# A change to a kernel

A Trainium2 kernel in raw Bass for eight cores. Each change is traced through the code before it is run; then its result is given, and at the end why.

## The inputs

From the reference program:

~~~python
D_MODEL = 1024
BATCH = 8
SEQ = 2048
DEPTH = 2
HEAD_DIM = 64
CONV_CH = D_MODEL // 4
LRU_WIDTH = D_MODEL // 4
LRU_HEADS = LRU_WIDTH // HEAD_DIM
ATT_WIDTH = D_MODEL // 2
ATT_HEADS = ATT_WIDTH // HEAD_DIM
D_MIX = CONV_CH + LRU_WIDTH + ATT_WIDTH
D_IN_PROJ = 2 * CONV_CH + 2 * LRU_WIDTH + 3 * ATT_WIDTH
IN_SPLITS = (CONV_CH, 2 * CONV_CH, 2 * CONV_CH + LRU_WIDTH, 2 * CONV_CH + 2 * LRU_WIDTH,
             2 * CONV_CH + 2 * LRU_WIDTH + ATT_WIDTH, 2 * CONV_CH + 2 * LRU_WIDTH + 2 * ATT_WIDTH)
CONV_KERNEL = 31
LRU_CONV_KERNEL = 4
LRU_C = 8.0
DILATED_PATTERNS = ((128, 1), (512, 4), (2048, 16))
ROPE_THETA = 10000.0
N_MEM = 256
MEM_HEADS = 4
MEM_HEAD_DIM = D_MODEL // MEM_HEADS
D_FF = 2816
FFN_CONV_KERNEL = 3
EPS = 1e-6
def setup_inputs(seed: int = 0) -> dict:
    key = jax.random.key(seed)
    ks = iter(jax.random.split(key, 40))
    L = DEPTH
    f32 = jnp.float32
    def nrm(shape, fan_in):
        return jax.random.normal(next(ks), shape, f32) * (fan_in ** -0.5)
    def gain(shape):
        return 1.0 + 0.05 * jax.random.normal(next(ks), shape, f32)
    def bias(shape):
        return 0.02 * jax.random.normal(next(ks), shape, f32)
    x = jax.random.normal(next(ks), (BATCH, SEQ, D_MODEL), f32)
    mem = jax.random.normal(next(ks), (BATCH, N_MEM, D_MODEL), f32)
    u = jax.random.uniform(next(ks), (L, LRU_WIDTH), f32, 0.9, 0.999)
    a0 = u ** (1.0 / LRU_C)
    lru_lambda = jnp.log(a0) - jnp.log1p(-a0)
    blk = LRU_WIDTH // LRU_HEADS
    return {
        "x": x,
        "mem": mem,
        "g_mix_pre": gain((L, D_MODEL)),
        "w_in": nrm((L, D_MODEL, D_IN_PROJ), D_MODEL),
        "conv_w": nrm((L, CONV_KERNEL, CONV_CH), CONV_KERNEL),
        "conv_b": bias((L, CONV_CH)),
        "conv_ln_g": gain((L, CONV_CH)),
        "conv_ln_b": bias((L, CONV_CH)),
        "lru_conv_w": nrm((L, LRU_CONV_KERNEL, LRU_WIDTH), LRU_CONV_KERNEL),
        "lru_conv_b": bias((L, LRU_WIDTH)),
        "lru_w_a": nrm((L, LRU_HEADS, blk, blk), blk),
        "lru_b_a": bias((L, LRU_WIDTH)),
        "lru_w_i": nrm((L, LRU_HEADS, blk, blk), blk),
        "lru_b_i": bias((L, LRU_WIDTH)),
        "lru_lambda": lru_lambda,
        "w_out": nrm((L, D_MIX, D_MODEL), D_MIX),
        "g_mix_post": gain((L, D_MODEL)),
        "g_mem_pre": gain((L, D_MODEL)),
        "g_mem_kv": gain((L, D_MODEL)),
        "w_mem_q": nrm((L, D_MODEL, D_MODEL), D_MODEL),
        "w_mem_kv": nrm((L, D_MODEL, 2 * D_MODEL), D_MODEL),
        "w_mem_o": nrm((L, D_MODEL, D_MODEL), D_MODEL),
        "g_mem_post": gain((L, D_MODEL)),
        "g_ffn_pre": gain((L, D_MODEL)),
        "w_up": nrm((L, D_MODEL, 2 * D_FF), D_MODEL),
        "ffn_conv_w": nrm((L, FFN_CONV_KERNEL, 2 * D_FF), FFN_CONV_KERNEL),
        "ffn_conv_b": bias((L, 2 * D_FF)),
        "w_down": nrm((L, D_FF, D_MODEL), D_FF),
        "g_ffn_post": gain((L, D_MODEL)),
    }
~~~

## The kernel

This version passes the check below. Parts that the changes do not touch are left out, as marked.

~~~python
import contextlib
import numpy as np
import concourse.bass as bass
import concourse.mybir as mybir
from concourse.bass_utils import run_bass_kernel_spmd
F32 = mybir.dt.float32
BF16 = mybir.dt.bfloat16
AF = mybir.ActivationFunctionType
ALU = mybir.AluOpType
S = 2048
D = 1024
NL = 2
TB = 512
NTB = 4
NMEM = 256
DFF = 2816
NGC = 22
HT = 1024
EPS = 1e-6
NCORES = 8
# ... lines 21 to 27 stand in the diff
    _o += _w
# ... lines 29 to 35 stand in the diff
def tbs(tb):
    return slice(tb * TB, (tb + 1) * TB)
def hts(h):
    return slice(h * HT, (h + 1) * HT)
class Book:
    def __init__(self, handles, past):
# ... lines 42 to 47 left out
    def hit(self, sem, *events, by=1):
        self.count[sem] += by
        for e in events:
            self.spot[e] = (sem, self.count[sem])
        return self.handles[sem], by
    def due(self, engine, *events):
        args = []
        for e in events:
            if self.past is None:
                continue
            sem, value = self.past.spot[e]
            if self.seen.get((engine, sem), 0) < value:
                self.seen[(engine, sem)] = value
                args.append((self.handles[sem], value))
        return args
# ... lines 63 to 67 left out
        emptied = []
# ... lines 69 to 80 left out
    def take(self, ring, n, key):
        held = self.rings.setdefault(ring, [])
        i = len(held)
        held.append(key)
        self.slot_of[(ring, key)] = i % n
        return i % n, [held[i - n]] if i >= n else []
    def slot(self, ring, key):
        return (self if self.past is None else self.past).slot_of.get((ring, key), 0)
# ... lines 89 to 109 left out
class Weights:
# ... lines 111 to 122 left out
        self.asked = 0
    def slot(self, w):
        return self.index[w] % 4
def program(nc, bk, wts, dr, sb, psum):
    ps = [psum[:, b * TB:(b + 1) * TB] for b in range(8)]
    XH, HH, PAR, MSK, MEAN, IDENT, CST = (sb[n] for n in ("XH", "HH", "PAR", "MSK", "MEAN", "IDENT", "CST"))
# ... lines 129 to 135 stand in the diff
    YFH = [HH[h].rearrange("p c t -> p (c t)").bitcast(F32).rearrange("p (c t) -> p c t", c=4) for h in range(2)]
    EPSAP, ONEAP = CST[:, 0:1], CST[:, 1:2]
    def par(l, name, i=0):
        c = PC[name] + i
        return PAR[:, l, c:c + 1]
    def pair(b):
        return psum[:, b * TB:b * TB + HT]
# ... lines 143 to 148 left out
    def pe_stat_y(pe, nm):
        tile = ("norm", nm)
        b, emptied = bk.open_tile(tile, 2, hold=True)
        for c in range(8):
            for w in bk.due("pe", ("consts",), ("sq", nm, c), *(emptied if c == 0 else [])):
                pe.wait_ge(*w)
            for tq in range(2):
                mm = pe.matmul(ps[b + tq], MEAN, SQY[:, bk.slot("sqy", (nm, c)), tbs(tq)], start=c == 0, stop=c == 7)
            mm.then_inc(*bk.hit("full", ("sq_used", nm, c), *([("full", tile)] if c == 7 else [])))
            yield
        bk.close_tile(tile)
    def pe_stat_x(pe, nm):
        tile = ("norm", nm)
        b, emptied = bk.open_tile(tile, 2, hold=True)
        for c in range(8):
            for tq in range(2):
                for w in bk.due("pe", ("consts",), ("sq", nm, c, tq), *(emptied if c == 0 else [])):
                    pe.wait_ge(*w)
                pe.matmul(ps[b + tq], MEAN, SQX[:, bk.slot("sqx", (nm, c, tq)), :], start=c == 0, stop=c == 7).then_inc(
                    *bk.hit("full", ("sq_used", nm, c, tq), *([("full", tile)] if c == 7 and tq == 1 else [])))
            yield
        bk.close_tile(tile)
    def act_root(act, nm, width=HT):
        tile = ("norm", nm)
        b = bk.bank(tile)
        slot, prev = bk.take("rs", 2, nm)
        for w in bk.due("act", ("consts",), ("full", tile), *[("rs_used", key) for key in prev]):
            act.wait_ge(*w)
        act.activation(out=RS[:, slot, 0:width], in_=psum[:, b * TB:b * TB + width], func=AF.Ln, bias=EPSAP, scale=1.0).then_inc(
# ... lines 178 to 180 left out
        act.activation(out=RS[:, slot, 0:width], in_=RS[:, slot, 0:width], func=AF.Exp, scale=-0.5).then_inc(
# ... lines 182 to 185 left out
    def act_pre(act, nm):
        l, kind, h = nm
        for c in range(8):
            for tq in range(2):
                slot, prev = bk.take("sqx", 4, (nm, c, tq))
# ... lines 191 to 224 left out
    def dve_post(dve, nm, src):
        l, kind, h = nm
        def scale(c):
# ... lines 228 to 245 left out
        b, emptied = bk.open_tile(tile)
# ... lines 247 to 251 left out
        mm.then_inc(*bk.hit("full", ("full", tile), *([("w_used", w)] if used else [])))
    def pe_half(pe, tile, w, rhs, events):
        b, emptied = bk.open_tile(tile, 2)
        s = wts.slot(w)
        for tq in range(2):
            for kc in range(8):
                for x in bk.due("pe", *((("w", w), *emptied) if kc + tq == 0 else ()), *events(kc)):
                    pe.wait_ge(*x)
                mm = pe.matmul(ps[b + tq], WS[:, s, kc, :], rhs(kc, tq), start=kc == 0, stop=kc == 7)
        mm.then_inc(*bk.hit("full", ("full", tile), ("w_used", w)))
# ... lines 262 to 284 left out
    def act_y(act, l, kind, h, oc, dst, before):
        tile = ("y", l, kind, h, oc)
        nm = (l, kind, h)
        slot, prev = bk.take("sqy", 2, (nm, oc))
# ... lines 289 to 313 left out
        for ch in range(2):
# ... lines 315 to 321 left out
        for name, ch, w in some:
# ... lines 323 to 325 left out
    def pe_v(pe, l, blk):
        tile = ("v", l, blk)
        h, i = blk // 8, blk % 8
        b, emptied = bk.open_tile(tile)
        for kc in range(8):
            for w in bk.due("pe", *((("wv", l), *emptied) if kc == 0 else ()), ("h", l, "mix_pre", kc, h)):
                pe.wait_ge(*w)
            mm = pe.matmul(ps[b], HH[h][:, kc, 128 * i:128 * i + 128], WV[:, kc, :], start=kc == 0, stop=kc == 7)
        mm.then_inc(*bk.hit("full", ("full", tile)))
    def act_project(act, weave, l, h):
        if l == 0 and h == 0:
            run(act_pre(act, (l, "mix_pre", 0)))
        if h == 0:
            weave.add(act_pre(act, (l, "mix_pre", 1)), 2)
        for i in range(8):
            if i % 4 == 0:
                act_b(act, l, h, i // 4)
            blk = 8 * h + i
            tile = ("v", l, blk)
            for w in bk.due("act", ("full", tile), ("ones_v", l), *([("v_out", l, blk - 2)] if blk >= 2 else [])):
                act.wait_ge(*w)
            act.copy(out=VS[:, blk % 2, :, :].rearrange("p a (c d) -> p a c d", c=3)[:, :, 0:3:2, :],
# ... lines 348 to 355 stand in the diff
                tile = ("a_gate", l, ch, tb)
                before = [("glu", l, *glu_at(4 * h + 2 * ch + tq - 2))] if 4 * h + 2 * ch + tq >= 2 else []
                for w in bk.due("act", ("full", tile), *stored(l, 0), *before):
                    act.wait_ge(*w)
                act.activation(out=SGT[:, tq, :], in_=ps[bk.bank(tile)], func=AF.Sigmoid).then_inc(
# ... lines 361 to 363 left out
    def act_b(act, l, h, ch):
        for tq in range(2):
            tb = 2 * h + tq
            tile = ("b_x", l, ch, tb)
            for w in bk.due("act", ("full", tile), *stored(l, 0)):
                act.wait_ge(*w)
            act.copy(out=BX[:, ch, 4 + tb * TB:4 + (tb + 1) * TB], in_=ps[bk.bank(tile)]).then_inc(
                *bk.hit("bx", ("bx", l, ch, tb), ("emptied", tile)))
        for tq in range(2):
            tb = 2 * h + tq
            tile = ("b_gate", l, ch, tb)
            for w in bk.due("act", ("full", tile)):
# ... lines 376 to 389 stand in the diff
        return [("x_stored", l, h)] if l else [("h", 0, "mix_pre", 7, h)]
    def dve_project(dve, weave, l, h):
        if l == 0 and h == 0:
            dve_first(dve)
            run(dve_pre(dve, (l, "mix_pre", 0)))
        elif h == 0:
            weave.add(dve_post(dve, (l - 1, "ffn_post", 1), yf))
        for i, (g, tq) in enumerate(GROUPS):
            for qk in range(2):
# ... lines 399 to 407 stand in the diff
            for tq in range(2):
                tb = 2 * h + tq
                tile = ("a_val", l, ch, tb)
                for w in bk.due("dve", ("full", tile), ("glu_s", l, ch, tb)):
                    dve.wait_ge(*w)
                dve.tensor_tensor(out=UPB[:, ch, 32 + tb * TB:32 + (tb + 1) * TB], in0=ps[bk.bank(tile)], in1=SGT[:, tq, :],
# ... lines 414 to 419 stand in the diff
    def moved(l, h):
        return [("moved", l, h, n) for n in range(8)]
    def dve_rope(dve, l, h, g, tq, qk):
        tb = 2 * h + tq
        n, slot = rotation(h, g, tq, qk)
        for i, (ab, cs) in enumerate(((0, 0), (1, 1), (0, 1), (1, 0))):
            tile = ("rope", l, g, tb, qk, ab)
            for w in bk.due("dve", ("full", tile), ("csn", l, tb), *([("rot", l, h, n - 1, i // 2)] if n else [])):
                dve.wait_ge(*w)
            dve.tensor_tensor(out=RT[:, i, :], in0=ps[bk.bank(tile)], in1=CSN[:, tq, cs, :], op=ALU.mult).then_inc(
                *bk.hit("rope", ("rope", l, h, n, i), *([("emptied", tile)] if i >= 2 else [])))
        for ab in range(2):
            before = [("moved", l, h, n - 4)] if n >= 4 else [("h", l, "mix_pre", 7, 1), *stored(l, h)] if h else stored(l, h)
            for w in bk.due("dve", ("rope", l, h, n, 2 * ab + 1), *before):
                dve.wait_ge(*w)
            dve.tensor_tensor(out=STG[h][:, slot, ab, :], in0=RT[:, 2 * ab, :], in1=RT[:, 2 * ab + 1, :],
                              op=(ALU.subtract, ALU.add)[ab]).then_inc(*bk.hit("rot", ("rot", l, h, n, ab)))
    def pool_project(pool, l):
        if l:
            for w in bk.due("pool", ("full", ("y", l - 1, "ffn_post", 1, 7))):
                pool.wait_ge(*w)
        pool_feed(pool, wts.index[("in", l, 0, 4)] + 3)
        pool.dma_start(out=WV.rearrange("p k (a c) -> p k a c", a=4), in_=dr["w_in"][l, 16:20].rearrange("a p k c -> p k a c")).then_inc(
            *bk.hit("wv", ("wv", l), by=16))
        pool.dma_start(out=IDENT, in_=dr["ident"]).then_inc(*bk.hit("setup_pool", ("ident", l), by=16))
        for a in range(4):
            pool.dma_start(out=GW[:, a, :], in_=dr["gw"][l, a]).then_inc(*bk.hit("gw", ("gw", l), by=16))
        pool.memset(VS.rearrange("p s a c -> p (s a c)"), 1.0).then_inc(*bk.hit("ones_v", ("ones_v", l)))
        pool_feed(pool, wts.index[("in", l, 1, 4)])
        for w in bk.due("pool", ("sq_used", (l, "mix_pre", 1), 7, 1)):
            pool.wait_ge(*w)
        pool.dma_start(out=MSK.rearrange("p a t -> p (a t)"), in_=dr["msk"]).then_inc(*bk.hit("masks", ("masks", l), by=16))
        pool_feed(pool, wts.index[("in", l, 1, 1)])
    def sp_project(sp, l, h):
        for tq in range(2):
            tb = 2 * h + tq
            if h:
                before = [("rope", l, 0, rotation(0, 1, tq, 1)[0], 3)]
            else:
                before = [("y_used", l - 1, "ffn_post", 0, 7)] if l else []
            for w in bk.due("sp", *before):
                sp.wait_ge(*w)
            for i, name in enumerate(("cos", "sin")):
                sp.dma_start(out=CSN[:, tq, i, :], in_=dr[name][:, tbs(tb)]).then_inc(*bk.hit("csn%d" % tq, ("csn", l, tb), by=16))
        if l == 0 and h == 0:
            for w in bk.due("sp", ("w", ("in", 0, 0, 8))):
                sp.wait_ge(*w)
            for c in range(8):
                sp.dma_start(out=XH[1][:, c, :], in_=dr["xT"][c * 128:(c + 1) * 128, hts(1)]).then_inc(
                    *bk.hit("xin4", *[("x_in", 1, i) for i in range(4)], by=16))
        for i, (g, tq) in enumerate(GROUPS):
            for qk in range(2):
                n, slot = rotation(h, g, tq, qk)
                for w in bk.due("sp", ("rot", l, h, n, 0), ("rot", l, h, n, 1)):
                    sp.wait_ge(*w)
                for hd in range(4):
                    for ab in range(2):
                        at = 64 * (hd % 2) + 32 * ab
                        sp.dma_start(out=(QT, KT)[qk][at:at + 32, 2 * g + hd // 2, tbs(2 * h + tq)],
                                     in_=STG[h][32 * hd:32 * hd + 32, slot, ab, :]).then_inc(*bk.hit("mv%d" % slot, ("moved", l, h, n), by=16))
                blk = 8 * h + 2 * i + qk
                if l and h == 0:
                    sp_store_x(sp, l, 1, blk)
                for w in bk.due("sp", ("v_staged", l, blk)):
                    sp.wait_ge(*w)
                sp.dma_start(out=dr["vd"][:, 128 * blk:128 * blk + 128, :].rearrange("a t c -> t a c"), in_=VS[:, blk % 2, :, :]).then_inc(
                    *bk.hit("vd%d" % (blk % 2), ("v_out", l, blk), by=16))
    def sp_store_x(sp, l, h, c):
        for w in bk.due("sp", ("x", (l - 1, "ffn_post", h), c)):
            sp.wait_ge(*w)
        sp.dma_start(out=dr["xd"][h, c], in_=XH[h][:, c, :]).then_inc(*bk.hit("xst%d" % h, ("x_stored", l, h), by=16))
# ... lines 491 to 495 left out
    def unit_parts(u):
        p, pat, m, i = u
        if pat == 2:
            return [(slice(4 * m + j, S, 16), slice(4 * m + j, S, 16)) for j in range(4)]
        if pat == 0:
            i0 = 4 * m + 2 * i
            blk = [slice(128 * n, 128 * n + 128) for n in range(i0 - 1, i0 + 2)]
# ... lines 503 to 508 left out
    def values_of(u):
        p, pat, m, i = u
        if pat == 0:
            i0 = 4 * m + 2 * i
            c0, c1 = slice(256 * i, 256 * i + 128), slice(256 * i + 128, 256 * i + 256)
# ... lines 514 to 516 left out
    def p_tile(l, u):
        p, pat, m, i = u
# ... lines 519 to 523 left out
    def rows(hh):
        return slice(64 * hh, 64 * hh + 64)
    def pe_scores(pe, l, t):
        u = UNITS[t]
        p, pat = u[0], u[1]
        tile = ("score", l, t)
        b, emptied = bk.open_tile(tile, 2, at=2 * (t % 2))
        for w in bk.due("pe", *emptied, ("ident", l), ("masks", l), *[("moved", l, h, 4 * (p // 2) + i) for h in range(2) for i in range(4)]):
            pe.wait_ge(*w)
# ... lines 533 to 539 stand in the diff
                               stop=j == len(parts) - 1)
        mm.then_inc(*bk.hit("full", ("full", tile)))
    def v_block(p, pat, n, hh):
        return VR[:, bk.slot("vr", (p, pat)), n, 64 * hh:64 * hh + 128]
    def pe_values(pe, l, t):
        u = UNITS[t]
        p, pat, m, i = u
        if pat == 2:
            return
        tile = ("o", l, p, m)
        if pat == 0 and i == 0:
# ... lines 551 to 553 left out
            for r in range(16):
                for hh in range(2):
                    mm = pe.matmul(ps[4 + hh][:, r:TB:16], v_block(p, 2, r, hh), P2[:, r // 4, hh, 128 * (r % 4) + 32 * m:128 * (r % 4) + 32 * m + 32],
                                   start=r == 0, stop=False)
            if m == 3:
                mm.then_inc(*bk.hit("full", ("p2_used", l, p), ("v_used", l, p, 2)))
        for w in bk.due("pe", ("v_in", l, p, pat), ("pexp", l, t)):
            pe.wait_ge(*w)
        src, _ = p_tile(l, u)
        parts = values_of(u)
        for j, (n, cols) in enumerate(parts):
            for hh in range(2):
                mm = pe.matmul(ps[4 + hh][:, cols], v_block(p, pat, n, hh), src[:, hh, 128 * j:128 * j + 128], start=False,
                               stop=t in LAST and j == len(parts) - 1)
        mm.then_inc(*bk.hit("full", ("pv_done", l, u), *([("full", tile)] if t in LAST else []),
                            *([("v_used", l, p, pat)] if m == 3 and i == 1 else [])))
    def pe_beside(pe, l, t):
        for tb in range(NTB):
# ... lines 572 to 580 left out
    def pe_mix(pe, l):
        for t in range(NU + 5):
            if t < NU:
                pe_scores(pe, l, t)
            if 2 <= t < NU + 2:
                pe_values(pe, l, t - 2)
# ... lines 587 to 598 stand in the diff
        tile = (kind, l, tb)
        b, emptied = bk.open_tile(tile, at=7)
        for w in bk.due("pe", *emptied, *[(kind + "_in", l, ch, tb) for ch in range(2)]):
            pe.wait_ge(*w)
        for ch in range(2):
            mm = pe.matmul(ps[7], MEAN, SQ[:, 2 * (kind == "norm") + ch, :], start=ch == 0, stop=ch == 1)
        mm.then_inc(*bk.hit("full", ("full", tile)))
    def it_at(it):
        return it // 2, it % 2
    def pe_gate(pe, l, it, n):
        ch, hf = it_at(it)
        a, tq = n // 2, n % 2
        tile = ("lru", l, it, n)
        b, emptied = bk.open_tile(tile, at=6)
        for w in bk.due("pe", *emptied, ("gw", l), ("ub", l, it)):
            pe.wait_ge(*w)
        pe.matmul(ps[6], GW[:, 2 * a + ch, :], UB[:, tbs(tq)], start=True, stop=True).then_inc(*bk.hit("full", ("full", tile)))
    def act_mix(act, l):
        act_lambda(act, l)
        for t in range(NU + 5):
            if t < NU:
                u = UNITS[t]
                wd = unit_width(u)
                tile = ("score", l, t)
                dst, before = p_tile(l, u)
                for w in bk.due("act", ("full", tile), *before):
                    act.wait_ge(*w)
                act.activation(out=dst[:, :, 0:wd], in_=pair(bk.bank(tile)).rearrange("p (a t) -> p a t", a=2)[:, :, 0:wd], func=AF.Exp,
                               scale=0.125).then_inc(*bk.hit("pexp", ("pexp", l, t), ("emptied", tile)))
# ... lines 628 to 630 left out
    def act_den(act, l, p, m):
# ... lines 632 to 638 left out
        act.activation(out=R2[:, n % 2, :], in_=R2[:, n % 2, :], func=AF.Exp, scale=-1.0).then_inc(*bk.hit("rinv", ("rinv", l, p, m)))
    def act_beside(act, l, t):
        for tb in range(NTB):
# ... lines 642 to 644 left out
            if k == 20:
                for ch in range(2):
                    for w in bk.due("act", ("centred", l, ch, tb), *([("full", ("norm", l, tb - 1))] if tb else [])):
                        act.wait_ge(*w)
                    act.activation(out=SQ[:, 2 + ch, :], in_=AC[tb % 2][:, ch, :], func=AF.Square).then_inc(*bk.hit("sq", ("norm_in", l, ch, tb)))
# ... lines 650 to 663 left out
        tile = ("conv", l, ch, tb)
# ... lines 665 to 667 left out
            *bk.hit("conv", ("conv", l, ch, tb), ("emptied", tile)))
# ... lines 669 to 701 left out
        ch, hf = it_at(it)
# ... lines 703 to 709 left out
        ch, hf = it_at(it)
# ... lines 711 to 731 left out
    def dve_mix(dve, l):
        dve_lambda(dve, l)
        for t in range(NU + 5):
# ... lines 735 to 742 left out
            if t - 4 in LAST:
# ... lines 744 to 747 left out
                for hh in range(2):
                    ins = dve.tensor_tensor(out=QT[rows(hh), p, tbs(m)], in0=OS[rows(hh), n % 2, hh, :], in1=R2[rows(hh), n % 2, :], op=ALU.mult)
# ... lines 750 to 755 left out
        for at, name in ((8, "lru_b_a"), (10, "lru_b_i"), (12, "conv_ln_g"), (14, "conv_ln_b")):
# ... lines 757 to 759 left out
    def dve_beside(dve, l, t):
        for tb in range(NTB):
# ... lines 762 to 768 left out
            if k == 24:
                for ch in range(2):
                    for w in bk.due("dve", ("ln_rs", l, tb), ("centred", l, ch, tb)):
                        dve.wait_ge(*w)
                    dve.tensor_tensor(out=AC[tb % 2][:, ch, :], in0=AC[tb % 2][:, ch, :], in1=RS[:, tb % 2, 0:TB], op=ALU.mult).then_inc(
                        *bk.hit("ln", ("scaled", l, ch, tb)))
            if k == 27:
                for ch in range(2):
                    for w in bk.due("dve", ("silu", l, ch, tb), ("scaled", l, ch, tb)):
                        dve.wait_ge(*w)
                    dve.tensor_scalar(out=AC[tb % 2][:, ch, :], in0=AC[tb % 2][:, ch, :], scalar1=par(l, "conv_ln_g", ch),
                                      scalar2=par(l, "conv_ln_b", ch), op0=ALU.mult, op1=ALU.add).then_inc(*bk.hit("ln", ("z", l, ch, tb)))
                for ch in range(2):
                    for w in bk.due("dve", ("z", l, ch, tb)):
                        dve.wait_ge(*w)
                    dve.tensor_tensor(out=CA[:, ch, tbs(tb)], in0=AC[tb % 2][:, ch, :], in1=RS[:, ch, TB:HT], op=ALU.mult).then_inc(
# ... lines 785 to 787 left out
        for tb in range(NTB):
# ... lines 789 to 791 left out
    def dve_tap(dve, l, it, j):
        ch, hf = it_at(it)
        src = BX[:, ch, 1 + j + HT * hf:1 + j + HT * hf + HT]
        if j == 0:
            for w in bk.due("dve", ("bpad", l), *[("bx", l, ch, tb) for tb in range(2 * hf + 2)], *([("ub", l, it - 1), ("iu", l, it - 1)] if it else [*stored(l, 1), *moved(l, 1)])):
                dve.wait_ge(*w)
            dve.tensor_scalar(out=U, in0=src, scalar1=par(l, "lru_conv_w", 4 * ch), scalar2=par(l, "lru_conv_b", ch),
                              op0=ALU.mult, op1=ALU.add).then_inc(*bk.hit("u", ("u", l, it, 0)))
        else:
            for w in bk.due("dve", ("u", l, it, j - 1)):
                dve.wait_ge(*w)
            dve.scalar_tensor_tensor(out=U, in0=src, scalar=par(l, "lru_conv_w", 4 * ch + j), in1=U, op0=ALU.mult, op1=ALU.add).then_inc(
                *bk.hit("u", ("u", l, it, j)))
    def dve_recur(dve, l, it, n):
        ch, hf = it_at(it)
        if n == 0:
            for w in bk.due("dve", ("gate", l, it, 1), ("u", l, it, 3)):
                dve.wait_ge(*w)
            dve.tensor_tensor(out=T3, in0=T3, in1=U, op=ALU.mult).then_inc(*bk.hit("lru", ("iu", l, it)))
        elif n == 1:
            for w in bk.due("dve", ("iu", l, it), ("beta", l, it), ("decay", l, it)):
                dve.wait_ge(*w)
            dve.tensor_tensor(out=T3, in0=T3, in1=T1, op=ALU.mult).then_inc(*bk.hit("lru", ("biu", l, it)))
            for w in bk.due("dve", ("biu", l, it), *([("carry", l, it - 1)] if hf else [])):
                dve.wait_ge(*w)
            dve.tensor_tensor_scan(out=T1, data0=T2, data1=T3, initial=CST[:, 16:17] if hf else 0.0, op0=ALU.mult, op1=ALU.add).then_inc(
                *bk.hit("lru", ("scan", l, it)))
        else:
            for w in bk.due("dve", ("scan", l, it), *[("bg", l, ch, 2 * hf + tq) for tq in range(2)]):
                dve.wait_ge(*w)
            if hf == 0:
# ... lines 823 to 848 stand in the diff
                sp.wait_ge(*w)
            for c in range(8):
                sp.dma_start(out=XH[h][:, c, :], in_=dr["xd"][h, c] if l else dr["xT"][c * 128:(c + 1) * 128, hts(h)]).then_inc(
                    *bk.hit("xre%d" % h, ("x_back", l, h), by=16))
        for w in bk.due("sp", ("attn", l, 3, 3), ("cat", l, 1, 3)):
# ... lines 854 to 859 stand in the diff
    def pe_kv_stat(pe, l):
        nm = (l, "kv", 0)
        b, emptied = bk.open_tile(("norm", nm), hold=True)
        for c in range(8):
            for w in bk.due("pe", ("sq", nm, c), *(emptied if c == 0 else [])):
                pe.wait_ge(*w)
            mm = pe.matmul(ps[b][:, 0:NMEM], MEAN, SQX[:, bk.slot("sqx", (nm, c)), 0:NMEM], start=c == 0, stop=c == 7)
            mm.then_inc(*bk.hit("full", ("sq_used", nm, c), *([("full", ("norm", nm))] if c == 7 else [])))
# ... lines 868 to 871 left out
    def pe_kv(pe, weave, l):
        for oc in range(8):
# ... lines 874 to 876 left out
            for kc in range(8):
                for w in bk.due("pe", ("w", w_), *emptied, ("memn", l, kc)):
                    pe.wait_ge(*w)
                mm = pe.matmul(ps[b][:, 0:NMEM], WS[:, wts.slot(w_), kc, :], MN[:, kc, :], start=kc == 0, stop=kc == 7)
            mm.then_inc(*bk.hit("full", ("full", tile), ("w_used", w_)))
            weave.tick()
        for n in range(8):
# ... lines 884 to 888 left out
            for mt in range(2):
                for kc in range(8):
                    mm = pe.matmul(ps[b][:, 128 * mt:128 * mt + 128], MN[:, kc, 128 * mt:128 * mt + 128], WS[:, wts.slot(w_), kc, :],
                                   start=kc == 0, stop=kc == 7)
            mm.then_inc(*bk.hit("full", ("full", tile), ("w_used", w_)))
# ... lines 894 to 907 left out
    def pe_cross_scores(pe, l, u):
        hd, tb = u
        for mt in range(2):
            tile = ("cs", l, u, mt)
            b, emptied = bk.open_tile(tile)
            for dc in range(2):
                for w in bk.due("pe", *emptied, ("km", l, 2 * hd + dc), ("qm", l, 2 * hd + dc, tb)):
                    pe.wait_ge(*w)
                mm = pe.matmul(ps[b], KM[:, 2 * hd + dc, 128 * mt:128 * mt + 128], QM[:, 2 * hd + dc, tbs(tb)], start=dc == 0, stop=dc == 1)
            mm.then_inc(*bk.hit("full", ("full", tile)))
    def pe_cross_values(pe, l, u):
        hd, tb = u
        i = 2 * CROSSES.index(u)
        tile = ("cd", l, u)
        b, emptied = bk.open_tile(tile)
        for mt in range(2):
            for w in bk.due("pe", *emptied, ("pm", l, u, mt)):
                pe.wait_ge(*w)
            mm = pe.matmul(ps[b], MEAN, PM[:, (i + mt) % 4, :], start=mt == 0, stop=mt == 1)
        mm.then_inc(*bk.hit("full", ("full", tile)))
        for dc in range(2):
            tile = ("co", l, u, dc)
            b, emptied = bk.open_tile(tile)
            for mt in range(2):
                for w in bk.due("pe", *emptied, *[("vm", l, n) for n in range(8)]):
                    pe.wait_ge(*w)
                mm = pe.matmul(ps[b], VM[:, mt, 256 * hd + 128 * dc:256 * hd + 128 * dc + 128], PM[:, (i + mt) % 4, :],
                               start=mt == 0, stop=mt == 1)
            mm.then_inc(*bk.hit("full", ("full", tile)))
# ... lines 937 to 941 left out
    def act_kv_norm(act, l):
        nm = (l, "kv", 0)
        for c in range(8):
            slot, prev = bk.take("sqx", 4, (nm, c))
# ... lines 946 to 972 left out
                                                                                    ("emptied", tile)))
# ... lines 974 to 1017 left out
    DOWN = [(0, 0), (1, 0), (0, 1), (1, 1)] + [(oc, part) for oc in range(2, 8) for part in range(2)]
# ... lines 1019 to 1027 left out
        at = {}
        for n, (oc, part) in enumerate(DOWN):
# ... lines 1030 to 1039 left out
            mm.then_inc(*bk.hit("full", ("wd_used", l, n), *([("full", tile)] if part else [])))
# ... lines 1041 to 1093 left out
        c0 = PC["ffn_conv_w"]
# ... lines 1095 to 1104 left out
        oc, part = DOWN[n % len(DOWN)]
# ... lines 1106 to 1114 left out
        before = []
# ... lines 1116 to 1136 left out
    with nc.Block() as block:
# ... lines 1138 to 1256 left out
        def _(sp):
            for l in range(NL):
                sp.dma_start(out=PAR[:, l, :], in_=dr["par"][l]).then_inc(*bk.hit("setup_sp", ("par",), by=16))
            for c in range(8):
                sp.dma_start(out=XH[0][:, c, :], in_=dr["xT"][c * 128:(c + 1) * 128, hts(0)]).then_inc(
# ... lines 1262 to 1268 left out
            for h in range(2):
                for c in range(8):
                    for w in bk.due("sp", ("x", (NL - 1, "ffn_post", h), c)):
                        sp.wait_ge(*w)
                    sp.dma_start(out=dr["outT"][c * 128:(c + 1) * 128, hts(h)], in_=XH[h][:, c, :]).then_inc(*bk.hit("out", ("out",), by=16))
            sp.wait_ge(bk.handles["out"], 16 * 16)
def sbuf_map(nc):
    base = -(-nc.sbuf_base // 64) * 64
    t = {}
    def put(name, shape, dtype, offset):
        n = int(np.prod(shape[1:])) * (4 if dtype == F32 else 2)
        t[name] = nc.alloc_sbuf_tensor_at(name, shape, dtype, offset=offset)[:]
        return offset + n
    o = base
    xa = base
    xb = put("XA", [128, 8, HT], F32, xa)
    ha = put("XB", [128, 8, HT], F32, xb)
    o = put("HA", [128, 8, HT], BF16, ha)
    o = put("HB", [128, 8, HT], BF16, o)
# ... lines 1288 to 1305 stand in the diff
        t["STG"].append(t["STG%d" % h])
# ... lines 1307 to 1314 stand in the diff
    o = put("QT", [128, 4, S], BF16, o)
    o = put("KT", [128, 4, S], BF16, o)
    put("PP", [128, 4, 2, TB], BF16, o)
    o = put("CSN", [128, 2, 2, TB], F32, o)
# ... lines 1319 to 1325 stand in the diff
    o = put("AC1", [128, 2, TB], F32, o)
    t["AC"] = [t["AC0"], t["AC1"]]
    o = put("QM", [128, 8, S], BF16, z)
    o = put("YT", [128, 8, HT], F32, o)
    put("PM", [128, 4, TB], BF16, o)
    o = put("MT", [128, 8, NMEM], F32, o)
    put("DN", [128, 2, TB], F32, o)
    o = put("MN", [128, 8, NMEM], BF16, o)
    o = put("KM", [128, 8, NMEM], BF16, o)
    put("VM", [128, 2, D], BF16, o)
    o = put("G", [128, NGC, HT], BF16, z)
    o = put("YFX0", [128, 4, HT], F32, o)
# ... lines 1338 to 1340 left out
    o = put("UU", [128, 2, HT], F32, o)
    o = put("FIX", [128, 2 * NGC, 3], F32, o)
    t["YFX"] = [t["YFX0"], t["YFX1"]]
    return t
def build_once(past):
    nc = bass.Bass("TRN2", target_bir_lowering=False)
    dr = {}
    for name, shape in (("xT", [D, S]), ("memT", [D, NMEM]), ("par", [NL, 128, NPAR]), ("w_in", [NL, W_IN_EXT // 128, 128, 8, 128]),
# ... lines 1349 to 1355 stand in the diff
    dr["outT"] = nc.dram_tensor("outT", [D, S], F32, kind="ExternalOutput").ap()
    with contextlib.ExitStack() as es:
        sb = sbuf_map(nc)
        psum = es.enter_context(nc.psum_tensor("psum", [128, 8 * TB], F32))
        handles = {s: es.enter_context(nc.semaphore("s_" + s)) for s in SEMAPHORES}
        bk = Book(handles, past)
        program(nc, bk, Weights(), dr, sb, psum)
# ... lines 1363 to 1381 left out
def _prep_shared(inp):
# ... lines 1383 to 1390 left out
    w_in_ext = np.ascontiguousarray(w_in[:, :, cols])
    assert w_in_ext.shape[2] == W_IN_EXT
    par = np.zeros((NL, 128, NPAR), np.float32)
    def vec(name, v, nch):
        par[:, :, PC[name]:PC[name] + nch] = f(v).reshape(NL, nch, 128).transpose(0, 2, 1)
    for n in ("g_mix_pre", "g_mix_post", "g_mem_pre", "g_mem_kv", "g_mem_post", "g_ffn_pre", "g_ffn_post"):
        vec(n, inp[n], 8)
# ... lines 1398 to 1405 stand in the diff
    par[:, :, PC["ffn_conv_w"]:PC["ffn_conv_w"] + 132] = fw
    gw = np.zeros((NL, 4, 128, 128), np.float32)
    wa = f(inp["lru_w_a"])
    wi = f(inp["lru_w_i"])
    for ch in range(2):
        for hh in range(2):
            gw[:, ch, 64 * hh:64 * hh + 64, 64 * hh:64 * hh + 64] = wa[:, 2 * ch + hh]
            gw[:, 2 + ch, 64 * hh:64 * hh + 64, 64 * hh:64 * hh + 64] = wi[:, 2 * ch + hh]
    cosT, sinT, msk = _host_tables()
    def tile_w(w):
        L_, K_, N_ = w.shape
        return np.ascontiguousarray(w.reshape(L_, K_ // 128, 128, N_ // 128, 128).transpose(0, 3, 2, 1, 4))
    return {
# ... lines 1419 to 1425 stand in the diff
    x = np.asarray(inputs["x"], dtype=np.float32)
    mem = np.asarray(inputs["mem"], dtype=np.float32)
    in_maps = []
    for b in range(NCORES):
        m = dict(shared)
        m["xT"] = np.ascontiguousarray(x[b].T)
        m["memT"] = np.ascontiguousarray(mem[b].T)
# ... lines 1433 to 1437 left out
~~~

## The check

Each version is built for the chip and then run in the instruction-level simulator with its race detector on. The run must end, and the outputs must be finite and agree with the reference within bounds. A version can fail by a data race, a semaphore race, a deadlock, NaN or inf, wrong values, a read of memory that it has not written, or a refusal by the build. The simulator fills memory that was never written with NaN and refuses most reads of bytes that still belong to an earlier tile. The race detector takes semaphore waits and drains, with what follows from them, as order. Queue order serves between TensorE's matmuls and transposes, except in the row-tile case below; on another engine it does not order a compute instruction's write after an earlier compute instruction's read, whatever the distance. It also counts as data races, when nothing orders them, two engines on one PSUM bank and 32-partition quadrant, reads included; two matmuls from different row tiles of one tiling mode into one bank and quadrant; and two Pool instructions in which different Q7 cores both read or both write the same 16 partitions, the cores being counted from each operand's start partition. A wait on an engine's compute instruction covers its earlier compute instructions. Most reads of SBUF or PSUM bytes last written under another tensor's name are refused, padding included.

## Change 1, to the kernel above

~~~diff
--- before.py
+++ after.py
@@ -21,7 +21,7 @@
 PC = {}
 _o = 0
 for _n, _w in [("g_mix_pre", 8), ("g_mix_post", 8), ("g_mem_pre", 8), ("g_mem_kv", 8), ("g_mem_post", 8),
-               ("g_ffn_pre", 8), ("g_ffn_post", 8), ("conv_w", 62), ("conv_b", 2), ("conv_ln_g", 2),
+               ("g_ffn_pre", 8), ("g_ffn_post", 8), ("conv_w", 64), ("conv_b", 2), ("conv_ln_g", 2),
                ("conv_ln_b", 2), ("lru_conv_w", 8), ("lru_conv_b", 2), ("lru_b_a", 2), ("lru_b_i", 2),
                ("lru_lambda", 2), ("ffn_conv_w", 132), ("ffn_conv_b", 44)]:
     PC[_n] = _o
@@ -29,7 +29,7 @@
 NPAR = _o
 W_IN_EXT = 2560
 SEMAPHORES = ["setup_sp", "setup_pool", "masks", "xin0", "xin1", "xin2", "xin3", "xin4", "sqv", "xst0", "xst1", "xre0", "xre1", "consts", "full", "sq", "rs", "h", "x",
-              "y", "ynorm", "ws0", "ws1", "ws2", "ws3", "wv", "gw", "csn0", "csn1", "ones_v", "rope", "rot", "mv0", "mv1", "mv2", "mv3", "vs", "vd0", "vd1",
+              "y", "ynorm", "ws0", "ws1", "ws2", "ws3", "wv", "gw", "csn0", "csn1", "ones_v", "rope", "rot", "mv0", "mv1", "mv2", "mv3", "xf0", "xf1", "xf2", "vs", "vd0", "vd1",
               "vr0", "vr1", "vr2", "vr3", "vr4", "pexp", "o_out", "rinv", "attn", "diag", "glu_s", "glu", "conv", "ln", "silu",
               "bx", "bg", "lam", "lamv", "u", "ub", "gate", "decay", "beta", "lru", "memx", "memn", "km", "vm", "qm", "pm",
               "den", "om", "ug", "halo", "tap", "gelu", "fix", "g", "wd0", "wd1", "wd2", "out"]
@@ -129,7 +129,7 @@
     SQY, SQX, RS, WS = (sb[n] for n in ("SQY", "SQX", "RS", "WS"))
     WV, VS, GW, CSN, RT, QT, KT, VR, PP, P2, OS, R2, CA = (
         sb[n] for n in ("WV", "VS", "GW", "CSN", "RT", "QT", "KT", "VR", "PP", "P2", "OS", "R2", "CA"))
-    UPB, STG, DGS, SGT, AC, BG, BX, UB, U, T1, T2, T3 = (sb[n] for n in ("UPB", "STG", "DGS", "SGT", "AC", "BG", "BX", "UB", "U", "T1", "T2", "T3"))
+    UPB, STG, X4, TAPS, SGT, AC, BG, BX, UB, U, T1, T2, T3 = (sb[n] for n in ("UPB", "STG", "X4", "TAPS", "SGT", "AC", "BG", "BX", "UB", "U", "T1", "T2", "T3"))
     SQ = SQY.rearrange("p a t -> p (a t)").rearrange("p (a t) -> p a t", a=4)
     YT, QM, MT, MN, KM, VM, PM, DN = (sb[n] for n in ("YT", "QM", "MT", "MN", "KM", "VM", "PM", "DN"))
     G, WD, GT, UU, YFX, FIX = (sb[n] for n in ("G", "WD", "GT", "UU", "YFX", "FIX"))
@@ -348,8 +348,6 @@
                      in_=ps[bk.bank(tile)].rearrange("p (a c d) -> p a c d", a=4, c=2)).then_inc(
                 *bk.hit("vs", ("v_staged", l, blk), ("emptied", tile)))
             weave.tick()
-            if h:
-                act_diag(act, l, i)
         for ch in range(2):
             for tq in range(2):
                 tb = 2 * h + tq
@@ -376,14 +374,6 @@
                 act.wait_ge(*w)
             act.activation(out=BG[:, ch, tbs(tb)], in_=ps[bk.bank(tile)], func=AF.Gelu_apprx_tanh).then_inc(
                 *bk.hit("bg", ("bg", l, ch, tb), ("emptied", tile)))
-    def act_diag(act, l, part):
-        if part == 0:
-            for w in bk.due("act", ("ident", l), ("par",), ("h", l, "mix_pre", 7, 1), *stored(l, 1)):
-                act.wait_ge(*w)
-        for n in range(8 * part, min(8 * part + 8, 62)):
-            ins = act.activation(out=DGS[:, n // 31, n % 31, :], in_=IDENT, func=AF.Identity, scale=par(l, "conv_w", n))
-            if n % 31 == 30:
-                ins.then_inc(*bk.hit("diag", ("diag", l, n // 31)))
     def glu_at(n):
         return (n % 4) // 2, 2 * (n // 4) + n % 2
     def stored(l, h):
@@ -399,9 +389,12 @@
                 dve_rope(dve, l, h, g, tq, qk)
                 weave.tick()
         weave.finish()
+        if h:
+            dve_taps(dve, l)
         if h == 0:
             for w in bk.due("dve", *stored(l, 0), *moved(l, 0)):
                 dve.wait_ge(*w)
+            dve.memset(UPB[:, :, 32 + S:], 0.0)
             dve.memset(UPB[:, :, 0:32], 0.0).then_inc(*bk.hit("glu", ("upad", l)))
             dve.memset(BX[:, :, 0:4], 0.0).then_inc(*bk.hit("glu", ("bpad", l)))
         for ch in range(2):
@@ -414,6 +407,15 @@
                                   op=ALU.mult).then_inc(*bk.hit("glu", ("glu", l, ch, tb), ("emptied", tile)))
         if h == 0:
             run(dve_pre(dve, (l, "mix_pre", 1)))
+    def dve_taps(dve, l):
+        for w in bk.due("dve", ("ident", l), ("par",), ("h", l, "mix_pre", 7, 1), *stored(l, 1)):
+            dve.wait_ge(*w)
+        for ch in range(2):
+            c0 = PC["conv_w"] + 32 * ch
+            taps = PAR[:, l, c0:c0 + 32].unsqueeze(2).to_broadcast([128, 32, 32])
+            eye = IDENT[:, 128:160].unsqueeze(1).to_broadcast([128, 32, 32])
+            dve.tensor_tensor(out=TAPS[ch].rearrange("p c a j -> p (c a) j"), in0=eye, in1=taps, op=ALU.mult).then_inc(
+                *bk.hit("diag", ("diag", l, ch)))
     def rotation(h, g, tq, qk):
         n = 4 * (2 * g + tq) // 2 + qk
         return n, n % 4
@@ -533,7 +535,7 @@
         wd = unit_width(u)
         parts = unit_parts(u)
         for hh in range(2):
-            pe.matmul(ps[b + hh][:, 0:wd], IDENT, MSK[:, pat // 2, 0:wd], start=True, stop=False)
+            pe.matmul(ps[b + hh][:, 0:wd], IDENT[:, 0:128], MSK[:, pat // 2, 0:wd], start=True, stop=False)
         for j, (keys, queries) in enumerate(parts):
             for hh in range(2):
                 mm = pe.matmul(ps[b + hh][:, 128 * j:128 * j + 128], KT[rows(hh), p, keys], QT[rows(hh), p, queries], start=False,
@@ -587,12 +589,14 @@
             pe_beside(pe, l, t)
     def pe_conv(pe, l, tb, ch, part):
         tile = ("conv", l, ch, tb)
+        n = 2 * tb + ch
         if part == 0:
             b, emptied = bk.open_tile(tile, at=6 + ch)
-            for w in bk.due("pe", *emptied, ("diag", l, ch), ("upad", l), ("glu", l, ch, tb)):
+            for w in bk.due("pe", *emptied, ("diag", l, ch), ("x4", l, n)):
                 pe.wait_ge(*w)
-        for j in range(4 * part, min(4 * part + 4, 31)):
-            mm = pe.matmul(ps[6 + ch], DGS[:, ch, j, :], UPB[:, ch, 2 + j + tb * TB:2 + j + (tb + 1) * TB], start=j == 0, stop=j == 30)
+        for c in range(4):
+            mm = pe.matmul(ps[6 + ch][32 * c:32 * c + 32, :], TAPS[ch][:, c, part, :], X4[:, n % 3, c, 4 * part:4 * part + TB],
+                           start=part == 0, stop=part == 7)
         if part == 7:
             mm.then_inc(*bk.hit("full", ("full", tile)))
     def pe_ln(pe, l, tb, kind):
@@ -823,26 +827,9 @@
                 dve.tensor_copy(out=CST[:, 16:17], in_=T1[:, HT - 1:HT]).then_inc(*bk.hit("lru", ("carry", l, it)))
             dve.tensor_tensor(out=BG[:, ch, hts(hf)], in0=T1, in1=BG[:, ch, hts(hf)], op=ALU.mult).then_inc(*bk.hit("lru", ("lru_out", l, it)))
     def sp_mix(sp, l):
-        for n in range(12):
-            p, pat = n // 3, (2, 0, 1)[n % 3]
-            slot, prev = bk.take("vr", 5, (p, pat)) if l == 0 else (bk.slot("vr", (p, pat)), [((n - 5) // 3, (2, 0, 1)[(n - 5) % 3])] if n >= 5 else [])
-            before = [("v_used", l, *key) for key in prev]
-            if n == 0:
-                before += [("v_out", l, blk) for blk in range(14, 16)] + [("full", ("a_val", l, 1, 1))]
-            if n == 2:
-                before += [("full", ("a_val", l, 1, 3))]
-            for w in bk.due("sp", *before):
-                sp.wait_ge(*w)
-            src = dr["vd"][p]
-            if pat == 0:
-                src = src.rearrange("(j k) c -> k j c", k=128)
-            elif pat == 1:
-                src = src.rearrange("(m k r) c -> k m r c", m=4, k=128)
-            else:
-                src = src.rearrange("(k r) c -> k r c", k=128)
-            dst = VR[:, slot, :, :]
-            sp.dma_start(out=dst.rearrange("p (m r) c -> p m r c", m=4) if pat == 1 else dst, in_=src).then_inc(
-                *bk.hit("vr%d" % slot, ("v_in", l, p, pat), by=16))
+        for what, n in ([("x4", n) for n in range(3)] + [("v", n) for n in range(5)] + [("x4", 3), ("x4", 4), ("v", 5), ("v", 6), ("v", 7),
+                        ("x4", 5), ("x4", 6), ("v", 8), ("v", 9), ("v", 10), ("x4", 7), ("v", 11)]):
+            (sp_values if what == "v" else sp_taps)(sp, l, n)
         done = [[("full", ("conv", l, 1, 3)), ("u", l, 3, 3), ("full", ("lru", l, 3, 3)), ("cat", l, 1, 2)], [("lru_out", l, 3)]]
         for h in range(2):
             for w in bk.due("sp", *done[h]):
@@ -854,6 +841,36 @@
             sp.wait_ge(*w)
         for c in range(8):
             sp.dma_start(out=MT[:, c, :], in_=dr["memT"][c * 128:(c + 1) * 128, :]).then_inc(*bk.hit("memx", ("memx", l), by=16))
+    def sp_taps(sp, l, n):
+        tb, ch = n // 2, n % 2
+        before = [("full", ("conv", l, ch_, tb_)) for tb_, ch_ in [((n - 3) // 2, (n - 3) % 2)] if n >= 3]
+        for w in bk.due("sp", ("upad", l), *[("glu", l, ch, i) for i in range(4)], ("h", l, "mix_pre", 7, 1), *stored(l, 1), *before):
+            sp.wait_ge(*w)
+        for c in range(4):
+            for i in range(4):
+                at = 2 + i + TB * tb
+                sp.dma_start(out=X4[32 * i:32 * i + 32, n % 3, c, :], in_=UPB[32 * c:32 * c + 32, ch, at:at + TB + 28]).then_inc(
+                    *bk.hit("xf%d" % (n % 3), ("x4", l, n), by=16))
+    def sp_values(sp, l, n):
+        p, pat = n // 3, (2, 0, 1)[n % 3]
+        slot, prev = bk.take("vr", 5, (p, pat)) if l == 0 else (bk.slot("vr", (p, pat)), [((n - 5) // 3, (2, 0, 1)[(n - 5) % 3])] if n >= 5 else [])
+        before = [("v_used", l, *key) for key in prev]
+        if n == 0:
+            before += [("v_out", l, blk) for blk in range(14, 16)] + [("full", ("a_val", l, 1, 1))]
+        if n == 2:
+            before += [("full", ("a_val", l, 1, 3))]
+        for w in bk.due("sp", *before):
+            sp.wait_ge(*w)
+        src = dr["vd"][p]
+        if pat == 0:
+            src = src.rearrange("(j k) c -> k j c", k=128)
+        elif pat == 1:
+            src = src.rearrange("(m k r) c -> k m r c", m=4, k=128)
+        else:
+            src = src.rearrange("(k r) c -> k r c", k=128)
+        dst = VR[:, slot, :, :]
+        sp.dma_start(out=dst.rearrange("p (m r) c -> p m r c", m=4) if pat == 1 else dst, in_=src).then_inc(
+            *bk.hit("vr%d" % slot, ("v_in", l, p, pat), by=16))
     def CROSS(h):
         return [(hd, 2 * h + tq) for hd in range(4) for tq in range(2)]
     CROSSES = CROSS(0) + CROSS(1)
@@ -1288,18 +1305,18 @@
     t["XH"], t["HH"] = [t["XA"], t["XB"]], [t["HA"], t["HB"]]
     o = put("PAR", [128, NL, NPAR], F32, o)
     o = put("MEAN", [128, 128], BF16, o)
-    o = put("CST", [128, 32], F32, o)
+    o = put("CST", [128, 24], F32, o)
     o = put("SQY", [128, 2, HT], BF16, o)
     put("MSK", [128, 2, TB], BF16, o)
     o = put("SQX", [128, 4, TB], BF16, o)
     o = put("RS", [128, 2, HT], F32, o)
     o = put("WS", [128, 4, 8, 128], BF16, o)
     z = o
-    o = put("UPB", [128, 2, 32 + S], BF16, xa)
+    o = put("UPB", [128, 2, 34 + S], BF16, xa)
     o = put("BX", [128, 2, 4 + S], F32, o)
     put("SGT", [128, 2, TB], F32, o)
     o = put("AC0", [128, 2, TB], F32, o)
-    put("UB", [128, HT], BF16, o)
+    put("TAPS1", [128, 4, 8, 32], BF16, o)
     t["STG"] = []
     for h in range(2):
         put("STG%d" % h, [128, 4, 2, TB], BF16, (xa, xb)[h])
@@ -1307,8 +1324,11 @@
     o = xb
     for name in ("U", "T1", "T2", "T3"):
         o = put(name, [128, HT], F32, o)
-    put("DGS", [128, 2, 31, 128], BF16, o)
-    put("VR", [128, 5, 16, 192], BF16, ha)
+    o = put("X4", [128, 3, 4, TB + 28], BF16, o)
+    put("TAPS0", [128, 4, 8, 32], BF16, o)
+    t["TAPS"] = [t["TAPS0"], t["TAPS1"]]
+    o = put("VR", [128, 5, 16, 192], BF16, ha)
+    put("UB", [128, HT], BF16, o)
     put("WV", [128, 8, TB], BF16, z)
     o = put("CA", [128, 2, S], BF16, z)
     o = put("BG", [128, 2, S], BF16, o)
@@ -1319,7 +1339,7 @@
     put("P2", [128, 4, 2, TB], BF16, o)
     o = put("RT", [128, 4, TB], F32, o)
     o = put("VS", [128, 2, 4, 192], BF16, o)
-    o = put("IDENT", [128, 128], BF16, o)
+    o = put("IDENT", [128, 160], BF16, o)
     o = put("GW", [128, 4, 128], BF16, o)
     o = put("OS", [128, 2, 2, TB], F32, o)
     o = put("R2", [128, 2, TB], F32, o)
@@ -1349,7 +1369,7 @@
                         ("gw", [NL, 4, 128, 128]), ("w_out", [NL, 8, 128, 8, 128]), ("w_mq", [NL, 8, 128, 8, 128]),
                         ("w_mkv", [NL, 16, 128, 8, 128]), ("w_mo", [NL, 8, 128, 8, 128]), ("w_up", [NL, 2 * NGC, 128, 8, 128]),
                         ("w_dn", [NL, 8, 128, NGC, 128]), ("cos", [128, S]), ("sin", [128, S]), ("msk", [128, 2 * TB]),
-                        ("ident", [128, 128])):
+                        ("ident", [128, 160])):
         dr[name] = nc.dram_tensor(name, shape, F32, kind="ExternalInput").ap()
     dr["vd"] = nc.dram_tensor("vd", [4, S, 192], BF16).ap()
     dr["xd"] = nc.dram_tensor("xd", [2, 8, 128, HT], F32).ap()
@@ -1398,8 +1418,10 @@
     for n in ("conv_b", "conv_ln_g", "conv_ln_b", "lru_conv_b", "lru_b_a", "lru_b_i", "lru_lambda"):
         vec(n, inp[n], 2)
     vec("ffn_conv_b", inp["ffn_conv_b"], 44)
-    cw = f(inp["conv_w"]).reshape(NL, 31, 2, 128).transpose(0, 3, 2, 1).reshape(NL, 128, 62)
-    par[:, :, PC["conv_w"]:PC["conv_w"] + 62] = cw
+    cw = np.zeros((NL, 32, 256), np.float32)
+    cw[:, 0:31] = f(inp["conv_w"])
+    cw = cw.reshape(NL, 8, 4, 8, 32).transpose(0, 2, 4, 3, 1).reshape(NL, 128, 64)
+    par[:, :, PC["conv_w"]:PC["conv_w"] + 64] = cw
     lw = f(inp["lru_conv_w"]).reshape(NL, 4, 2, 128).transpose(0, 3, 2, 1).reshape(NL, 128, 8)
     par[:, :, PC["lru_conv_w"]:PC["lru_conv_w"] + 8] = lw
     fw = f(inp["ffn_conv_w"]).reshape(NL, 3, 44, 128).transpose(0, 3, 2, 1).reshape(NL, 128, 132)
@@ -1419,7 +1441,7 @@
         "par": par, "w_in": tile_w(w_in_ext), "gw": gw, "w_out": tile_w(f(inp["w_out"])), "w_mq": tile_w(f(inp["w_mem_q"])),
         "w_mkv": tile_w(f(inp["w_mem_kv"])), "w_mo": tile_w(f(inp["w_mem_o"])), "w_up": tile_w(f(inp["w_up"])),
         "w_dn": tile_w(f(inp["w_down"])), "cos": cosT, "sin": sinT, "msk": msk,
-        "ident": np.eye(128, dtype=np.float32),
+        "ident": np.concatenate([np.eye(128, dtype=np.float32), np.tile(np.eye(32, dtype=np.float32), (4, 1))], axis=1),
     }
 def kernel(**inputs):
     shared = _prep_shared(inputs)
~~~

### Trace

1. Hunks in order.
   - `conv_w` widens 62→64 columns; semaphores `xf0..2` are added.
   - `DGS` goes; `X4` and `TAPS` come. `act_diag` and its calls go.
   - `dve_project` gains `dve_taps` and a memset of `UPB[:, :, 32+S:]`.
   - `pe_scores` slices `IDENT[:, 0:128]`.
   - `pe_conv` becomes 8 parts × 4 column groups into bank 6+ch.
   - `sp_mix` interleaves `sp_taps` and `sp_values`.
   - Map: CST 32→24, UPB 34+S, TAPS1 in UB's old place, X4 and TAPS0 in XB, UB after VR, IDENT 160 wide.
   - Host: `conv_w` repacked, `ident` extended.

2. Tap algebra. The host reshape (8,4,8,32), transposed to (i, jj, chunk, a), puts tap 4a+i of channel 32·chunk+jj at partition 32i+jj, column 8·chunk+a. `c0 = PC["conv_w"] + 32 * ch` then selects chunks 4ch..4ch+3, so `(c a)` matches. The tiled eye has a 1 at j = p mod 32. X4 partition 32i+jj, group c, holds `UPB[32c+jj, ch, 2+i+TB*tb+t]`. Part a reads from offset 4a, which gives UPB column 2+(4a+i)+TB·tb+t; the old code used 2+j. First trip a=0, i=0 is tap 0. Middle trip a=3, i=2 is tap 14. Last trip a=7, i=3 is tap 31, whose weight is the host's zero. The values agree.

3. Bounds. The last rhs column is 28+512 = 540, X4's width. The largest UPB column is 2+3+1536+539 = 2080; UPB has 2082. Is column 2080 finite? `dve.memset(UPB[:, :, 32 + S:], 0.0)` writes 2080 and 2081, and the next DVE memset carries `upad`, which SP awaits. Zero times zero stays finite.

4. PSUM. Each output is `ps[6 + ch][32 * c:32 * c + 32, :]`, one quadrant. `start=part == 0` occurs once per quadrant. Would group c=1's start clear c=0's bits? The Trainium skill's PSUM page gives the zero region as the bank times the quadrants written, so no. All four use K=128 and therefore share the row tile; different column tiles may share a bank. The increment is on the c=3, part=7 matmul, and matmuls complete in order.

5. `dve_taps` operands. IDENT bf16 and PAR fp32, both SBUF at partition 0, broadcast to [128,32,32]; output is contiguous 1024 bf16. These are legal for VectorE. IDENT is loaded whole by the Pool cast DMA from [128,160], and `("ident", l)` is awaited. PAR is awaited.

6. Who held the new bytes? XB: U,T1,T2,T3 take 16384, X4 3·4·540·2 = 12960 to 29344, TAPS0 2048 to 31392, below 32768. The earlier holder is XH[1]. `dve_taps` and `sp_taps` both wait `("h", l, "mix_pre", 7, 1)` and `stored(l, 1)`, covering reads and the store. XA: UPB 8328, BX 16416, AC0 4096, giving 28840; TAPS1 ends at 30888. Its holder is XH[0]; DVE already waited `stored(l, 0)` and `moved(l, 0)` in h=0. STG0 ends at 8192, inside UPB, and `moved` covers it.

7. UB now occupies HA+30720 to 32768, exactly chunk 7 of HH[1]. Can it be written while PE still reads that chunk? UB's writer is left out, but UB holds U's copy, and `u` is produced by DVE after `dve_project`, where DVE awaited `("full", ("a_val", l, 1, 3))`. `sp_values` n=2 uses that same event to overwrite HB. A UB write following `("u", l, it, 3)` is therefore ordered, and the writer must have such a wait for its data to be right.

8. X4 reuse. Semaphore xf(n%3) gains 256 per n. n=3 waits conv 0 full, and PE had awaited `("x4", l, 0)` at 256 before that conv. So two DMA sets never share a semaphore in flight, and PE's reads precede the overwrite. UPB is complete because SP waits all four `glu` for its channel.

9. SP order: x4 0–2, v 0–4, x4 3, x4 4, v 5–7, x4 5, x4 6, v 8–10, x4 7, v 11. Does a v wait behind an x4 that PE reaches only after that v? x4 4 needs conv 1 (tb 0), before v5 = (1, pattern 1). x4 6 needs conv 3 (tb 1), before v8 = (2, pattern 1). x4 7 needs conv 4 (tb 2), before v11 = (3, pattern 1). `pe_beside`'s step numbers are left out; ln steps at k=20, 24, 27 suggest each conv pair ends within about one pair's attention units. No cycle shows. x4 0 and 1 need `upad`, `glu`, the last `h` and `stored(l, 1)`, none of which needs later SP work.

10. Reload of XH. h=0 waits conv (1,3) full, after which PE has read all X4, TAPS0 and TAPS1, and the SP copies out of UPB have landed. h=1 follows on SP with that wait already taken.

11. Lost waits. `act_diag` made ACT wait for `stored(l, 1)` and h. ACT's later writes to AC0 follow conv, which now waits diag and x4, and those wait more than before. T1–T3 follow U, whose first tap waits `stored(l, 1)`.

12. Space. PAR is 2·318·4 = 2544 (+16), CST 96 (−32), so z moves by −16; IDENT adds 64. z = base+125776 and the mix part is 86336, giving base+212112, 880 bytes below 208 KiB before base. CST columns printed reach 16; 24 suffices for those. The FFN part shifts −16.

13. GW, OS, R2 and AC1 move 64 bytes up relative to z, so GW ends at z+69952 instead of z+69888. Could the early GW load at l=1 touch an FFN tensor still being read by the woven `dve_post`? YFX0 ends at z+61440; the lines placing YFX1 and WD are left out. Printed lines show no such overlap, though this remains a residual risk.

14. Weighing. Algebra, bounds, PSUM and the slot ring close on printed lines. The riskiest new access is UB over HH[1] chunk 7, closed by DVE's wait on `a_val` (1,3). The open points are the 64-byte shift and the hidden step numbers. The forecast is a pass.

Verdict before the run: it passes the check (chance of passing: 68 in 100).

### Result

The version was refused by the build.

~~~text
AssertionError: SBUF tensor MEAN_48 offset=117360 not aligned to 32
  line 1385, in build: _, past = build_once(None)
  line 1378, in build_once: sb = sbuf_map(nc)
  line 1307, in sbuf_map: o = put("MEAN", [128, 128], BF16, o)
  line 1297, in put: t[name] = nc.alloc_sbuf_tensor_at(name, shape, dtype, offset=offset)[:]
~~~

## Trying a fix

The build refuses MEAN at offset 117360, which is 3667 times 32 plus 16. `o = put("PAR", [128, NL, NPAR], F32, o)` hands MEAN its offset. With `conv_w` at 62 columns NPAR was 316 and PAR took 2 * 316 * 4 = 2528 bytes, 79 times 32. The change to `("conv_w", 64)` makes NPAR 318 and PAR 2544 bytes, so every tensor behind it starts 16 bytes off. Step 12 counted the 16 bytes but not the alignment. A repair can give NPAR a multiple of 4; two unused columns at the end leave every column start alone. The same slip stands in UPB: `34 + S` gives 2 * 2082 * 2 = 8328 bytes, 8 past a multiple of 32, and BX follows. A width of `40 + S` gives 8352. X4 (12960), VR (30720), IDENT (320) and CST (96) keep the alignment.

~~~diff
--- before.py
+++ after.py
@@ -24,5 +24,5 @@
                ("g_ffn_pre", 8), ("g_ffn_post", 8), ("conv_w", 64), ("conv_b", 2), ("conv_ln_g", 2),
                ("conv_ln_b", 2), ("lru_conv_w", 8), ("lru_conv_b", 2), ("lru_b_a", 2), ("lru_b_i", 2),
-               ("lru_lambda", 2), ("ffn_conv_w", 132), ("ffn_conv_b", 44)]:
+               ("lru_lambda", 2), ("ffn_conv_w", 132), ("ffn_conv_b", 46)]:
     PC[_n] = _o
     _o += _w
@@ -1313,5 +1313,5 @@
     o = put("WS", [128, 4, 8, 128], BF16, o)
     z = o
-    o = put("UPB", [128, 2, 34 + S], BF16, xa)
+    o = put("UPB", [128, 2, 40 + S], BF16, xa)
     o = put("BX", [128, 2, 4 + S], F32, o)
     put("SGT", [128, 2, TB], F32, o)
~~~

PAR becomes 2560 bytes, so with CST 32 bytes shorter `z` returns to its offset before the change. BX starts at 8352, TAPS1 ends at 30912 of 32768, and the memset from `32 + S` covers all eight tail columns. The host writes 44 columns of `ffn_conv_b`; the two spare ones stay zero. The mix part ends 64 bytes later than before the change. What the refusal hid remains open: the order of the interleaved SP queue, and GW's 64-byte shift against left-out FFN tensors. Chance of passing: 66 in 100.

The patched version read memory that it had not written, or went out of bounds.

~~~text
RuntimeError: Attempt to read data for sbuf tensor YFX1_96 (id: 59) accessed memory that's potentially conflicting with
  - GW_81 (line 1297, 
~~~

### A second try, on top of the first

The alignment fault is gone: the map builds and the run starts. Behind it shows a fault that step 13 had left as a residual risk. A read of YFX1 meets bytes that GW holds; the message is cut after GW_81. In the map, `put("IDENT", [128, 160], BF16, o)` takes 320 bytes where 128 columns took 256, so GW ends at z + 69952 instead of z + 69888. YFX1's place is left out; it likely starts at z + 69888, where GW used to end. `pool_project` loads GW in layer 1 after the wait on `("full", ("y", l - 1, "ffn_post", 1, 7))`, which does not cover the `dve_post` of `ffn_post` half 1 woven into `dve_project`. A repair can put GW back and hold the 64 extra bytes elsewhere. A tensor of its own in front of `z` overlaps nothing of the FFN.

~~~diff
--- before.py
+++ after.py
@@ -414,5 +414,5 @@
             c0 = PC["conv_w"] + 32 * ch
             taps = PAR[:, l, c0:c0 + 32].unsqueeze(2).to_broadcast([128, 32, 32])
-            eye = IDENT[:, 128:160].unsqueeze(1).to_broadcast([128, 32, 32])
+            eye = sb["EYE"].unsqueeze(1).to_broadcast([128, 32, 32])
             dve.tensor_tensor(out=TAPS[ch].rearrange("p c a j -> p (c a) j"), in0=eye, in1=taps, op=ALU.mult).then_inc(
                 *bk.hit("diag", ("diag", l, ch)))
@@ -444,5 +444,6 @@
         pool.dma_start(out=WV.rearrange("p k (a c) -> p k a c", a=4), in_=dr["w_in"][l, 16:20].rearrange("a p k c -> p k a c")).then_inc(
             *bk.hit("wv", ("wv", l), by=16))
-        pool.dma_start(out=IDENT, in_=dr["ident"]).then_inc(*bk.hit("setup_pool", ("ident", l), by=16))
+        pool.dma_start(out=IDENT, in_=dr["ident"][:, 0:128]).then_inc(*bk.hit("setup_pool", ("ident", l), by=16))
+        pool.dma_start(out=sb["EYE"], in_=dr["ident"][:, 128:160]).then_inc(*bk.hit("setup_pool", ("ident", l), by=16))
         for a in range(4):
             pool.dma_start(out=GW[:, a, :], in_=dr["gw"][l, a]).then_inc(*bk.hit("gw", ("gw", l), by=16))
@@ -1307,4 +1308,5 @@
     o = put("MEAN", [128, 128], BF16, o)
     o = put("CST", [128, 24], F32, o)
+    o = put("EYE", [128, 32], BF16, o)
     o = put("SQY", [128, 2, HT], BF16, o)
     put("MSK", [128, 2, TB], BF16, o)
@@ -1340,5 +1342,5 @@
     o = put("RT", [128, 4, TB], F32, o)
     o = put("VS", [128, 2, 4, 192], BF16, o)
-    o = put("IDENT", [128, 160], BF16, o)
+    o = put("IDENT", [128, 128], BF16, o)
     o = put("GW", [128, 4, 128], BF16, o)
     o = put("OS", [128, 2, 2, TB], F32, o)
~~~

IDENT and GW regain their offsets relative to `z`, so GW ends at z + 69888 as in the passing kernel. `hit` records the count after both DMAs for `("ident", l)`, so DVE and PE wait for both. EYE is rewritten in layer 1 only after chains through the convolution. EYE's 64 bytes move `z` up: the mix part ends where it did in the built version, but the FFN part ends 64 bytes later, its total unseen. The SP order stays unproven. Chance of passing: 77 in 100.

The patched version passed the check.

The run confirms that all three faults are gone: the starts of MEAN and BX, and GW's overlap with YFX1; the patched version was not run on a chip. The UPB hunk was never tested alone. YFX1's start rests on left-out lines and the message, which names YFX1 and GW, does not name the reading instruction, so the woven `dve_post` as the reader is inferred. The two runs bound the place: GW ending at z + 69952 is refused, and GW ending at z + 69888 is not. The patch cures the faults and gives up 64 bytes in front of `z` and one more DMA per layer, for which `pe_scores` also waits. Holding GW's load until the woven reads end would be another repair; it was not run, and the weight loads behind it in the Pool queue would have to be kept from waiting with it.

## Why change 1 failed

The builder refuses an SBUF tensor whose offset is not a multiple of 32; the rule comes from its message. `sbuf_map` packs end to end: `return offset + n` rounds nothing, and only `base` is rounded, to 64. Before the change the sizes themselves kept the starts aligned: PAR and the 8320-byte UPB were both multiples of 32.

The second fault is one of lifetime. Two tensors may share bytes only if the last read of one is over before the other is written. The mix and FFN tensors both start from `z`, so a mix tensor that is loaded early in layer 1 must stay off whatever `dve_post` still reads of `ffn_post` half 1. The old 256-byte IDENT kept GW clear of YFX1. Making IDENT wider pushed GW over that edge, and the alignment refusal hid it. The run with GW back at its old place relative to `z` passed.

On a chip. The build refuses this version, so no program exists and nothing reaches a chip.

The trace in hindsight. Step 12 missed the first fault. Its sums are right: it computed "PAR is 2·318·4 = 2544 (+16)" and "z moves by −16", then used the figures only for a space total. It took for granted that any byte offset is acceptable. A remainder by 32, beside the one of the old size, would have shown the shift before the run. The round-up of `base` to 64 hinted that offsets matter.

Step 6 likewise wrote "UPB 8328" without testing where BX then starts. The Trainium skill's SBUF page asks only for alignment to the element size in an operand, which these offsets meet; the allocator's rule is stricter.

Step 13 asked the right question, named the woven `dve_post` and YFX1, and then let the risk pass because the printed lines show no overlap. They do not show the absence of one either. Step 14 kept the shift as an open point and still forecast a pass. The safe reading was that moving an early-loaded tensor past its old end needs either a known neighbour or a wait.

To carry over. When a change alters the width of a tensor in a hand-packed SBUF map that adds sizes without rounding, compute the start of each following tensor modulo 32 as well as the total. Then check that each moved tensor stays inside its old bytes, or that its writes are ordered after the last read of whatever else lies there, and later writes to those bytes after its own last read.
